# A change to a kernel

A Trainium2 kernel in Tile. Each change is traced through the code before it is run; then its result is given, and at the end why.

## The inputs

From the reference program:

~~~python
D_MODEL = 1024
BATCH = 1
SEQ = 256
DEPTH = 1
DEC_BATCH = 8
DEC_SEQ = 4
PAST_LEN = 2048
PAGE_SIZE = 128
D_CONV = D_MODEL // 2
CONV_WIDTH = 31
D_SSM = D_MODEL // 2
SSM_GROUP = 16
SSM_GROUPS = D_SSM // SSM_GROUP
SSM_STATE = 64
N_EXPERTS = 32
TOP_K = 4
D_FF = D_MODEL
SWIGLU_LIMIT = 7.0
SWIGLU_ALPHA = 1.702
DT_MIN = 1e-3
DT_MAX = 1e-1
LN_EPS = 1e-5
DN_ALPHA = (2 * DEPTH) ** 0.25
DN_BETA = (8 * DEPTH) ** -0.25
IN_COLS = 2 * D_CONV + D_SSM + 2 * D_MODEL
kernel_name = "gated_conv_s5_moe_decoder_step"
_first_inputs = setup_inputs
_narrow_inputs = setup_inputs
~~~

The reference program's inputs, by name, type and shape:

~~~text
x_prompt: float32 [1, 256, 1024]
x_sample: float32 [8, 4, 1024]
state_conv: float32 [1, 8, 30, 512]
state_ssm_re: float32 [1, 8, 32, 64]
state_ssm_im: float32 [1, 8, 32, 64]
c_prompt: float32 [1, 1024]
c_sample: float32 [8, 1024]
w_ada: float32 [1, 1024, 6144]
b_ada: float32 [1, 6144]
w_in: float32 [1, 1024, 3584]
b_in: float32 [1, 3584]
w_dw: float32 [1, 31, 512]
b_dw: float32 [1, 512]
conv_ln_g: float32 [1, 512]
conv_ln_b: float32 [1, 512]
w_pw: float32 [1, 512, 1024]
b_pw: float32 [1, 1024]
lam_re: float32 [1, 32, 64]
lam_im: float32 [1, 32, 64]
log_dt: float32 [1, 32]
b_re: float32 [1, 32, 64, 16]
b_im: float32 [1, 32, 64, 16]
c_re: float32 [1, 32, 16, 64]
c_im: float32 [1, 32, 16, 64]
d_skip: float32 [1, 32, 16]
w_sv: float32 [1, 512, 1024]
b_sv: float32 [1, 1024]
w_sg: float32 [1, 512, 1024]
b_sg: float32 [1, 1024]
w_out: float32 [1, 1024, 1024]
b_out: float32 [1, 1024]
ln1_g: float32 [1, 1024]
ln1_b: float32 [1, 1024]
w_router: float32 [1, 1024, 32]
b_router: float32 [1, 32]
w1: float32 [1, 32, 1024, 2048]
b1: float32 [1, 32, 2048]
w2: float32 [1, 32, 1024, 1024]
b2: float32 [1, 32, 1024]
ln2_g: float32 [1, 1024]
ln2_b: float32 [1, 1024]
~~~

## The kernel

This version passes the check below. Parts that the changes do not touch are left out, as marked.

~~~python
import concourse.bass as bass
from concourse import mybir
F32 = mybir.dt.float32
I32 = mybir.dt.int32
U32 = mybir.dt.uint32
BF16 = mybir.dt.bfloat16
F32R = mybir.dt.float32r
AF = mybir.ActivationFunctionType
ALU = mybir.AluOpType
PSUM = bass.MemoryType.PSUM
P = 128
LEAD, KEEP = 3, 2
# ... lines 13 to 16 left out
b2 o3 b3 k n1 o4 n2 o5 n3 o6 n4 o7 h0 p0 p1 p2 p3 p4 p5 p6 p7 p8 p9 h1""".split()
MED = {"hh0": 0, "mg0": 0, "hh1": 1, "mg1": 1, "cb": 2, "mgh0": 2, "cs": 3, "mgh1": 3, "bb": 4, "H0": 4, "ge": 4, "sq": 4,
       "vh": 4, "xsq0": 4, "H1": 5, "yh": 5, "xa0": 5, "zs": 6, "rs": 6, "xa1": 6, "U": 7, "sv2": 7,
       "xsq1": 7, "b1m": 2, "v": 8, "hm0": 8, "scr": 7, "r4": 9, "yx": 9, "hm1": 9}
SLOTS = 16
SBUF = 212 * 1024 - 4352
# ... lines 23 to 29 left out
class Mem:
    def __init__(self, nc, size):
        nc.alloc_sbuf_tensor("sbuf", (P, size // 4), F32, side="right")
        self.nc, self.base, self.size, self.n = nc, nc.sbuf_top, size, 0
    def at(self, off, shape, dt, name):
        self.n += 1
        return self.nc.alloc_sbuf_tensor_at(f"{name}.{self.n}", list(shape), dt, offset=self.base + off)[:]
class Region:
    def __init__(self, mem, lo, hi):
        self.mem, self.lo, self.hi, self.tags = mem, lo, hi, {}
    def take(self, size):
        o = self.lo
        self.lo += -(-size // 32) * 32
        assert self.lo <= self.hi, (self.lo, self.hi)
        return o
    def reserve(self, tag, size, bufs=1):
        if tag not in self.tags:
            self.tags[tag] = [self.take(size) for _ in range(bufs)]
        return self.tags[tag]
    def tile(self, shape, dt, name, tag=None, bufs=1):
        size = 2 if dt == BF16 else 4
        for n in shape[1:]:
            size *= n
        o = self.reserve(tag or name, size, bufs)
        o.append(o.pop(0))
        return self.mem.at(o[-1], shape, dt, name)
class Slots:
    def __init__(self, mem, offs, words):
        self.mem, self.ready, self.words, self.held = mem, list(offs), words, {}
    def get(self, name, at=0):
        assert self.ready and name not in self.held, (name, list(self.held))
        self.held[name] = self.ready.pop(self.ready.index(at) if at else 0)
        return self.view(name, name)
    def view(self, name, new, lo=0, n=None):
# ... lines 64 to 70 stand in the diff
    def psum(name, bufs=4, tag="mm"):
        return pm.tile([P, 512], F32, tag=tag, bufs=bufs, name=name)
    def tr(name):
        return psum(name, 3, "tr")
    def small(shape, name, dt=F32, r=fp):
        return r.tile(shape, dt, name)
    o = fp.take(2240)
    early, late = (Region(fp.mem, o, o + 2240) for _ in range(2))
    def med(name, shape=(4, 288), low=None):
        n = 1
        for d in shape:
            n *= d
        t = (ms.view(name, low) if low else ms.get(name, mo[MED[name]]))[:, 0:n]
# ... lines 84 to 89 stand in the diff
        nc.scalar.copy(hi.bitcast(F32R), x)
        e.tensor_tensor(lo.bitcast(F32R), x, hi, op=ALU.subtract)
    def on(key, least="V"):
        return {"V": V, "G": g, "A": nc.scalar}[ON.get(key, least)]
    def cp(key, out, in_, least="A"):
        e = on(key, least)
        (e.copy if e is nc.scalar else e.tensor_copy)(out, in_)
    def wsplit(name, x, half, k, e):
        hi = fp.tile([P, 1024], F32, tag="hi", bufs=3, name=f"{name}h{half}")
        lo = wr.view(name, f"{name}l{half}", 1024 * half, 1024)
        split(x[:, 1024 * half:1024 * half + 1024], hi, lo, e)
        return [y.rearrange("p (k n) -> p k n", k=k) for y in (hi, lo)]
    def mm3(out, w, x, ks=None):
        n = len(w)
        for k in ks or range(n):
            (wh, wl), (xh, xl) = ([a.bitcast(F32R) for a in p] for p in (w[k], x[k]))
            nc.tensor.matmul(out, wh, xh, start=k == 0, stop=False)
            nc.tensor.matmul(out, wh, xl, start=False, stop=False)
            nc.tensor.matmul(out, wl, xh, start=False, stop=k == n - 1)
    def tp(out, in_):
        n = in_.shape[0]
        nc.tensor.transpose(out, in_, ident[0:n, 0:n])
    q = nc.scalar
    g = nc.gpsimd
    V = nc.vector
    tt = V.tensor_tensor
    pk = small([P, 396], "pk")
    nc.sync.dma_start(pk, A["params"][:, 608:1004])
    wada = []
    def load_ada0(k):
        wada.append(slot(f"wada0_{k}"))
        nc.sync.dma_start(wada[k], A["w_ada"][0, k * P:(k + 1) * P, 0:2048])
    for k in range(2):
        load_ada0(k)
    pb = slot("pb")
# ... lines 125 to 131 stand in the diff
    vt = pk[:, 136:272]
    off, n = {}, 0
    for nm, w in (("b_ada", 48), ("b_in", 28), ("b_dw", 4), ("conv_ln_g", 4), ("conv_ln_b", 4), ("b_pw", 8),
                  ("b_sv", 8), ("b_sg", 8), ("b_out", 8), ("ln1_g", 8), ("ln1_b", 8)):
        off[nm] = n
        n += w
    wd = pk[:, 272:396].rearrange("p (k j) -> p k j", k=31)
    bre, bim = (pb[:, 256 * i:256 + 256 * i].rearrange("p (a c) -> p a c", a=16) for i in range(2))
    ct = pb[:, 512:1024].rearrange("p (i a c) -> p i a c", i=2, a=16)
    h0 = pb[:, 1024:1280].rearrange("p (i a s) -> p i a s", i=2, a=16)
    def vcol(n, j):
        return vt[:, off[n] + j:off[n] + j + 1]
    def vcols(n, k=8):
        return vt[:, off[n]:off[n] + k]
    sg9 = small([P, 72], "sg9", r=early)
    nc.scalar.activation(sg9, cTr, AF.Sigmoid)
    cT = small([P, 8, 32], "cT")
# ... lines 149 to 155 left out
    def mod_end(gi, m):
# ... lines 157 to 160 left out
        tt(o.rearrange("p (c i) s -> p c i s", c=4), pt.rearrange("p (i c s) -> p c i s", i=4, c=4)[:, :, :, 0:9],
           vt[:, 16 * gi:16 * gi + 16].rearrange("p (c i) -> p c i", c=4).unsqueeze(3).to_broadcast([P, 4, 4, 9]), op=ALU.add)
        return o
    pm0 = psum("mod0", 1, "md")
    for k in range(7):
        mod_k(pm0, k, wada[k])
        wr.free(f"wada0_{k}")
# ... lines 168 to 174 left out
    V.tensor_scalar(kq, th, 0.15915494309189535, MAGIC, op0=ALU.mult, op1=ALU.add)
    V.tensor_scalar(kq, kq, MAGIC, None, op0=ALU.subtract)
# ... lines 177 to 179 left out
    V.tensor_scalar(ut, th, 0.15915494309189535, None, op0=ALU.mult)
    def frac(x, tmp):
        V.tensor_scalar(tmp, x, MAGIC, None, op0=ALU.add)
        V.tensor_scalar(tmp, tmp, MAGIC, None, op0=ALU.subtract)
# ... lines 184 to 195 left out
    nc.scalar.activation(ang, ang, AF.Sin, scale=TWO_PI)
# ... lines 197 to 215 left out
    tt(fr, fr, den.unsqueeze(1).to_broadcast([P, 2, 16]), op=ALU.mult)
    bbt = med("bb", (4, 16, 16))
    bb, b1_, b2_ = bbt[:, 0:2], bbt[:, 2], bbt[:, 3]
    def bc16(x):
        return x.unsqueeze(2).to_broadcast([P, 16, 16])
# ... lines 221 to 228 left out
    o = fp.take(8192)
    c0 = fp.mem.at(o, [P, 2, 16, 32], F32, "c0")
    bq = fp.mem.at(o + 4096, [P, 2, 16, 32], F32, "bq")
    late2 = Region(fp.mem, o, o + 8192)
    ms.get("s4a", mo[8])
    ms.get("s4b", mo[9])
    scr4 = ms.view("s4a", "scr4", 0, 2048)
# ... lines 236 to 238 left out
    G = ((slice(0, 64), slice(0, 16)), (slice(64, 128), slice(16, 32)))
    for rr, cc in G:
# ... lines 241 to 243 left out
    for s in range(3):
# ... lines 245 to 249 left out
        for rr, cc in G:
# ... lines 251 to 254 left out
    io64 = iotaj[:, 0:64].unsqueeze(1).to_broadcast([P, 16, 64])
    ttab = scr4.rearrange("p (i a n) -> p i a n", i=2, a=16)
    tt(csn[:, 1], io64, u4.unsqueeze(2).to_broadcast([P, 16, 64]), op=ALU.mult)
    V.tensor_scalar(csn[:, 0], csn[:, 1], 0.25, None, op0=ALU.add)
    frac(csn, ttab)
    nc.scalar.activation(tab, tab, AF.Sin, scale=TWO_PI)
    ms.free("bb")
    H = [med(f"H{i}", (16, 73)) for i in range(2)]
    for i in range(2):
        nc.gpsimd.memset(H[i][:, :, 0:1], 0.0)
        nc.scalar.copy(H[i][:, :, 64:72], h0[:, i])
# ... lines 266 to 277 left out
    def make_cl(k):
        if k == 0:
            for rr, cc in G:
# ... lines 281 to 288 left out
        for i in range(2):
            on(f"C{k}{i}", "G").tensor_tensor(cld[i][:, :, k - 1], s4[:, i, o], s4[:, i, o + 1], op=ALU.subtract)
    hh = [med(f"hh{i}") for i in range(2)]
    mod_k(pm0, 7, wada[7])
    wr.free("wada0_7")
    m = h512("mods0")
    nc.scalar.copy(m, pm0)
    md0 = mod_end(0, m)
    def weights():
        for nm in ORDER:
# ... lines 299 to 306 left out
            elif s == "o" and j % 2 == 0:
                for n in ("sg", "sv"):
# ... lines 309 to 314 left out
    for nm in ORDER:
# ... lines 316 to 320 left out
    halves = list(weights())
    for i, (nm, n, b, *_) in enumerate(halves):
        if (n, b) not in seen:
            seen.add((n, b))
            loads.append((i - LEAD, 0, n, b))
    loads.sort(key=lambda x: x[0:2])
    loads = [x[2:] for x in loads]
    loaded, kept = {}, [0]
    def pump(n=None, b=None):
        while loads and (len(wr.ready) > KEEP or n and (n, b) not in loaded):
            m, i = loads.pop(0)
            t = loaded[m, i] = slot(f"{m}{i}")
            nc.sync.dma_start(t, A[m][i] if m != "w_ada" else A[m][0, i % 8 * P:(i % 8 + 1) * P, i // 8 * 2048:(i // 8 + 1) * 2048])
        return loaded.get((n, b))
    ws, todo, half = {}, iter(halves), {}
    def ahead(n=1):
        for _ in range(n):
            x = next(todo, None)
            if x:
                nm, n_, b, h, k = x
                ws[nm] = wsplit(f"{n_}{b}", pump(n_, b), h, k, on(nm, "G" if nm[0] in "po" else "V")) + [f"{n_}{b}"]
    def used(j):
        n = ws.pop(j)[2]
        half[n] = half.get(n, 0) + 1
# ... lines 345 to 365 stand in the diff
            ps = psum(f"mod{gi}", 1, "md")
            for k in range(8):
                mod_k(ps, k, pump("w_ada", 8 * gi + k))
                wr.free(f"w_ada{8 * gi + k}")
                if k < 7:
                    yield
            m = h512(f"mods{gi}")
            nc.scalar.copy(m, ps)
            yield
            md[gi] = mod_end(gi, m)
            yield
    steps = mod_steps()
    def proj(nm, x=hx, ps=None, ks=None):
        ps = ps or psum(f"z{nm}")
        h, l, _ = ws[nm]
        mm3(ps[:, 0:288], [(h[:, k], l[:, k]) for k in range(8)], x, ks)
        if not ks or 7 in ks:
# ... lines 383 to 385 left out
    cb = med("cb", (4, 286))
    cs = med("cs", (4, 8, 34))
    g.memset(cb[:, :, 0:30], 0.0)
    scr = med("scr", (4, 240))
    q.dma_start(scr, A["scT"])
    g.tensor_copy(cs[:, :, :, 0:30], scr.rearrange("p j (s w) -> p j s w", s=8))
    ms.free("scr")
    zs = med("zs")
    U = med("U", (16, 72))
    X = {}
# ... lines 396 to 401 left out
    def st_W(n):
        for x in X[f"w{n}"]:
            w_out(*x)
        if n == 3:
            wr.free("Qre", "Qim")
    def st_C(k):
        make_cl(k)
        if k == 4:
            wr.free("pb")
            ms.free("s4a", "s4b")
    def st_U(r):
        for s in range(4):
            o = U.rearrange("p (j r) n -> p r j n", r=4)[32 * s:32 * s + 32, r]
            i_ = zs.rearrange("p j (n s) -> p s j n", s=4)[32 * r:32 * r + 32, s]
            cp(f"U{r}{s}", o, i_, "G" if s % 2 else "A")
    def st_g(j):
        pg = proj(f"g{j}")
        X["sg"] = h512(f"sgl{j}")[:, 0:288]
        nc.scalar.activation(X["sg"], pg, AF.Sigmoid, bias=vcol("b_in", 4 + j))
        ahead()
    def st_a(j):
        pa, sg = proj(f"a{j}"), X["sg"]
        V.scalar_tensor_tensor(cb[:, j, 30:286], pa[:, 0:256], vcol("b_in", j), sg[:, 0:256], op0=ALU.add, op1=ALU.mult)
        V.scalar_tensor_tensor(cs[:, j, :, 30:34], pa[:, 256:288].rearrange("p (s i) -> p s i", i=4), vcol("b_in", j),
                               sg[:, 256:288].rearrange("p (s i) -> p s i", i=4), op0=ALU.add, op1=ALU.mult)
        ahead()
    def st_e(_):
        g.dma_start(O["conv_s"], cs[:, :, :, 4:34])
        g.dma_start(O["conv_p"], cb[:, :, 256:286])
    v = []
    def vt_(j):
        if not v:
            v.append(med("v"))
# ... lines 435 to 441 left out
    def conv1(j, n):
        for k in range(31):
            t = fp.tile([P, n, 256], F32, tag="tap", bufs=2, name=f"tap{k}") if k else vt_(slice(j, j + n))
            for i in range(n):
                nc.scalar.activation(t[:, i], cb[:, j + i, k:k + 256], AF.Identity, scale=wd[:, k, j + i:j + i + 1],
                                     bias=0.0 if k else vcol("b_dw", j + i))
            if k:
                g.tensor_tensor(vt_(slice(j, j + n)), vt_(slice(j, j + n)), t, op=ALU.add)
            yield
    taps = {"D": (x for j in range(2) for x in conv2(j)), "A": conv1(2, 2)}
# ... lines 452 to 454 left out
    def st_A(n):
        for _ in range(n):
            next(taps["A"], None)
    vs = small([P, 4, 8, 4], "vs")
    def st_x(i):
# ... lines 460 to 463 left out
        w = wd[:, :, i].unsqueeze(1).unsqueeze(1).to_broadcast([P, 8, 4, 31])
        on(f"x{i}", "G").tensor_tensor(t, c, w, op=ALU.mult)
    def st_X(i):
        t = X[f"x{i}"][:, 0:992].rearrange("p (s i k) -> p s i k", s=8, i=4)
        V.tensor_reduce(vs[:, i], t, axis=mybir.AxisListType.X, op=ALU.add)
        wr.free(f"win{i}")
# ... lines 470 to 475 left out
    def st_q(j):
        ps = proj(f"q{j}")
        nc.scalar.activation(gt(j), ps, AF.Sigmoid, bias=vcol("b_in", 12 + j))
        ahead()
        X["gates"] = X.get("gates", 0) + 1
        if X["gates"] == 16:
            ms.free("hh0", "hh1")
# ... lines 483 to 485 left out
    def st_S(n):
# ... lines 487 to 498 left out
        sl = slice(a0, a0 + na)
# ... lines 500 to 505 left out
        if n == 2:
            wr.free("W0", "W1")
# ... lines 508 to 510 left out
    after = (slice(1, 64), slice(0, 63)), (slice(72, 73), slice(63, 64))
    def st_r(_):
        X["r4"] = med("r4", (16, 64)).rearrange("p a n -> p (a n)")
        r4v = X["r4"].rearrange("p (a n) -> p a n", a=16)
        nc.scalar.copy(r4v, mag[:, 3].unsqueeze(2).to_broadcast([P, 16, 64]))
        g.memset(r4v[:, :, 0:1], 0.0)
    def st_R(n):
        wv, tv = X["wrov"], X["tmrv"]
        if n == 0:
            on("R00", "G").tensor_tensor(wv[:, 0], wv[:, 0], tv[:, 0], op=ALU.add)
            on("R01").tensor_tensor(wv[:, 1], wv[:, 1], tv[:, 1], op=ALU.subtract)
            scan(1)
        elif n == 1:
            on("R10", "G").tensor_tensor(tv[:, 0], wv[:, 1], csn[:, 1], op=ALU.mult)
            scan(0)
            on("R11").tensor_tensor(tv[:, 1], wv[:, 1], csn[:, 0], op=ALU.mult)
            ms.free("r4")
        elif n == 2:
            for i in range(2):
                for o, m in after:
                    on(f"R2{i}", "V" if i else "G").tensor_tensor(H[i][:, :, o], wv[:, 0, :, m], csn[:, i, :, m], op=ALU.mult)
        else:
            for i, op in ((1, ALU.add), (0, ALU.subtract)):
                for o, m in after:
                    on(f"R3{i}").tensor_tensor(H[i][:, :, o], H[i][:, :, o], tv[:, i, :, m], op=op)
            wr.free("wro", "tmr")
    def st_F(_):
# ... lines 538 to 541 left out
        hs0, hs1 = H[0][:, :, 64:72], H[1][:, :, 64:72]
        b8 = [Lr[:, 3].unsqueeze(2).to_broadcast([P, 16, 8]), Li[:, 3].unsqueeze(2).to_broadcast([P, 16, 8])]
# ... lines 544 to 549 left out
        for i in range(2):
            g.tensor_tensor(fs[:, i, :, 1:9], f1[:, i], ssm[:, i], op=ALU.add)
            g.tensor_copy(fs[:, i, :, 0:1], H[i][:, :, 72:73])
        q.dma_start(O["states"], fs)
    def st_L(i):
        clt.append(slot(f"CL{i}").rearrange("p (a k c) -> p a k c", k=4, a=16))
        g.memset(clt[i], 0.0)
        for n, (rr, cc) in enumerate(G):
            cp(f"L{i}{n}", clt[i][rr, :, :, cc], cld[i][rr])
        if i:
            wr.free("CLd")
    def st_t(_):
# ... lines 562 to 564 left out
        tt(X["dg"], ident[0:32, 0:32].unsqueeze(1).to_broadcast([32, 16, 32]), dsk.unsqueeze(2).to_broadcast([32, 16, 32]), op=ALU.mult)
    def st_T(_):
        ps, T, dg = psum("T"), X["T"], X["dg"]
        pv = ps.rearrange("p (j q) -> p j q", j=4)
        for j in range(4):
            for n in range(5):
                for r in range(4):
                    o, a = pv[32 * r:32 * r + 32, j], 4 * j + r
# ... lines 573 to 580 left out
        for s in range(4):
            for r in range(4):
                cp(f"T{r}{s}", T.rearrange("p (j r) q -> p r j q", r=4)[32 * s:32 * s + 32, r, :, 32 * s:P],
                   pv[32 * r:32 * r + 32, :, 0:P - 32 * s], "V" if s % 2 else "A")
    def st_y(r):
        if r == 0:
            X["yx"] = med("yx")
        ps = psum(f"y{r}")[:, 0:288].rearrange("p (j n) -> p j n", j=4)
        for j in range(4):
            a = 4 * j + r
            nc.tensor.matmul(ps[:, j], X["T"][:, a], U[:, a], start=True, stop=False)
            for i in range(2):
                nc.tensor.matmul(ps[:, j], clt[i][:, a].rearrange("p k c -> p (k c)"), H[i][:, a, 0:72], start=False, stop=i == 1)
        for s in range(4):
            cp(f"y{r}{s}", X["yx"].rearrange("p j (n s) -> p s j n", s=4)[32 * r:32 * r + 32, s], ps[32 * s:32 * s + 32],
               "A" if s % 2 else "V")
        if r == 3:
            wr.free("T", "CL0", "CL1")
# ... lines 599 to 618 stand in the diff
        h, l, _ = ws[f"{nm}{j - j % 2}"]
        c = slice(j % 2 * P, j % 2 * P + P)
        ps = psum(f"{nm}{j}")
        mm3(ps[:, 0:288], [(h[:, k, c], l[:, k, c]) for k in range(4)], x)
        if j % 2:
            used(f"{nm}{j - 1}")
# ... lines 625 to 631 stand in the diff
    lga = small([P, 16], "lga")
    def st_M(_):
        g1c, a2, b2 = md[1][:, 0:8], md[2][:, 0:8], md[1][:, 8:16]
        X.update(g1c=g1c, a2=a2, b2=b2)
        g.tensor_tensor(gb, g1c, vcols("b_out").unsqueeze(2).to_broadcast(b9), op=ALU.mult)
        g.tensor_scalar(a2, a2, 1.0, None, op0=ALU.add)
        g.tensor_tensor(t9, a2, vcols("ln1_b").unsqueeze(2).to_broadcast(b9), op=ALU.mult)
        g.tensor_tensor(b2, b2, t9, op=ALU.add)
        g.tensor_tensor(a2, a2, vcols("ln1_g").unsqueeze(2).to_broadcast(b9), op=ALU.mult)
        g.tensor_scalar(lga[:, 0:8], vcols("ln1_g"), ALPHA, None, op0=ALU.mult)
        g.tensor_scalar(lga[:, 8:16], vcols("ln1_b"), ALPHA, None, op0=ALU.mult)
    def b84(x, h):
        return x[:, 4 * h:4 * h + 4, 1:9].unsqueeze(3).to_broadcast([P, 4, 8, 4])
    def smp(x):
# ... lines 646 to 660 stand in the diff
    def st_E(_):
        st_D(100)
        st_A(100)
        fp.tags["hi"].insert(0, min(fp.tags["tap"]))
        ms.free("cb", "cs")
        X["on512"] = small([P, P], "on512", r=late2)
        g.memset(X["on512"], 1.0 / 512.0)
        g.tensor_tensor(v[0][:, :, 256:288].rearrange("p j (s i) -> p j s i", i=4), vs,
                        vcols("b_dw", 4).unsqueeze(2).unsqueeze(3).to_broadcast([P, 4, 8, 4]), op=ALU.add)
    def st_b(i):
        if i == 0:
            X["bs"] = slot("b1s")[0:32]
            nc.sync.dma_start(X["bs"], A["b1"][0])
        bs, bm = X["bs"], h512(f"bm{i}")[0:32, 0:256].bitcast(BF16)
        c = slice(512 * i, 512 * i + 512)
        for n, o in enumerate((b1h[0:32, c], bm)):
            cp(f"b{i}{n}", o, bs[:, c])
            if n:
                cp(f"b{i}2", b1h[32:64, c], bs[:, c])
            on(f"B{i}{n}", "G").tensor_tensor(bs[:, c], bs[:, c], o, op=ALU.subtract)
        cp(f"b{i}3", b1h[64:96, c], bs[:, c])
        if i == 3:
            wr.free("b1s")
# ... lines 684 to 686 left out
    def st_i(_):
        wrt = X["wrt"] = small([P, 8, 32], "wrt", r=late2)
        q.dma_start(wrt, A["w_router"][0].rearrange("(k p) e -> p k e", p=P))
        X["brt"] = small([P, 32], "brt", r=late)
        q.dma_start(X["brt"], A["b_router"].to_broadcast([P, 32]))
        X["tri"] = small([P, P], "tri", r=late2)
        q.dma_start(X["tri"], A["params"][:, 480:608])
    def st_I(_):
# ... lines 695 to 697 left out
        X["h2b"] = fp.tile([P, 2, 1024], F32, "h2b", "tab")
        X["bb"] = [b2[:, :, 0:1].to_broadcast([P, 8, P]), small([P, 8, 32], "b2s", r=late2)]
        g.tensor_copy(X["bb"][1].rearrange("p k (s i) -> p k s i", i=4), b2[:, :, 1:9].unsqueeze(3).to_broadcast([P, 8, 8, 4]))
        g.tensor_tensor(X["wrp"], X["wrt"], a2[:, :, 0:1].to_broadcast([P, 8, 32]), op=ALU.mult)
# ... lines 702 to 713 left out
    def st_n(i):
        if i == 0:
# ... lines 716 to 718 left out
            for c in (slice(0, 2), slice(2, 4)):
                tt(v[0][:, c], v[0][:, c], pmn[:, 0:288].unsqueeze(1).to_broadcast([P, 2, 288]), op=ALU.subtract)
            X["sq"] = med("sq")
            nc.scalar.activation(X["sq"], v[0], AF.Square)
        elif i == 1:
            pvr = psum("var")
            for j in range(4):
                nc.tensor.matmul(pvr[:, 0:288], X["on512"], X["sq"][:, j], start=j == 0, stop=j == 3)
            ms.free("sq")
            rs = X["rs"] = med("rs", (1, 288))[:, 0]
            nc.scalar.activation(rs, pvr[:, 0:288], AF.Sqrt, bias=cst["eps"])
        elif i == 2:
            V.reciprocal(X["rs"], X["rs"])
            X["sv2"] = med("sv2")
            for h in range(2):
                c = slice(2 * h, 2 * h + 2)
                on(f"n2{h}").tensor_tensor(v[0][:, c], v[0][:, c], X["rs"].unsqueeze(1).to_broadcast([P, 2, 288]), op=ALU.mult)
            ms.free("rs")
        elif i == 3:
            for j in range(4):
                nc.scalar.activation(X["sv2"][:, j], v[0][:, j], AF.Sigmoid, scale=vcol("conv_ln_g", j), bias=vcol("conv_ln_b", j))
# ... lines 740 to 752 stand in the diff
        g2 = h512("g2")[0:72, 0:P]
        nc.scalar.copy(g2, ps[0:72, 0:P])
        nc.sync.dma_start(modd.rearrange("s (c p) -> c s p", c=8), g2)
# ... lines 756 to 769 stand in the diff
        V.scalar_tensor_tensor(gt(j), pc, vcol("b_pw", j), gt(j), op0=ALU.add, op1=ALU.mult)
        on(f"p{j}").tensor_tensor(mg(j), mg(j), gt(j), op=ALU.add)
        xp = X["xa"][j // 4][:, j % 4, 0:256]
        nc.scalar.activation(xp, xp, AF.Identity, scale=ALPHA, bias=gb[:, j, 0:1])
        if j == 7:
            ms.free("v", "vh")
            wr.free("gt0", "gt1", "gt2")
    do = {n[3:]: f for n, f in locals().items() if n.startswith("st_")}
    for nm in ORDER:
        do[nm[0]](int(nm[1:] or 0))
# ... lines 780 to 786 stand in the diff
    def mean_mm(j):
        nc.tensor.matmul(pmu[:, 0:288], on1k, xa[j // 4][:, j % 4], start=j == 0, stop=j == 7)
    first = [psum(f"zo{j}") for j in range(3)]
    for ks in (range(0, 4), range(4, 6), range(6, 8)):
        for j in range(3):
            proj(f"o{j}", mp, first[j], ks)
    for j in range(8):
        ps = first[j][:, 0:288] if j < 3 else proj(f"o{j}", mp)
        ahead()
        xj = xa[j // 4][:, j % 4]
        V.scalar_tensor_tensor(xj[:, 0:256], ps[:, 0:256], g1c[:, j, 0:1], xj[:, 0:256], op0=ALU.mult, op1=ALU.add)
        ts = late.tile([P, 8, 4], F32, tag="ts", bufs=2, name=f"ts{j}")
        xs = xj[:, 256:288].rearrange("p (s i) -> p s i", i=4)
        tt(ts, ps[:, 256:288].rearrange("p (s i) -> p s i", i=4), g1c[:, j, 1:9].unsqueeze(2).to_broadcast([P, 8, 4]), op=ALU.mult)
        tt(xs, xs, ts, op=ALU.add)
        if j:
            mean_mm(j - 1)
    mean_mm(7)
    ms.free("mg0", "mg1", "mgh0", "mgh1")
    sq = [med(f"xsq{i}") for i in range(2)]
    hm = [med(f"hm{i}") for i in range(2)]
    pvr, plg = psum("var1"), psum("lg")
    nc.scalar.activation(rsc, ones[:, 0:3], AF.Sqrt)
    g.memset(h2[32:64, 2], 0.0)
    g.memset(h2[64:128, 2], 0.0)
# ... lines 812 to 814 left out
    pr, sa = slice(0, 256), slice(256, 288)
    for c in range(4):
        h, o = c // 2, 2 * (c % 2)
        x = xa[h][:, o:o + 2]
        tt(x, x, pmu[:, 0:288].unsqueeze(1).to_broadcast([P, 2, 288]), op=ALU.subtract)
        nc.scalar.activation(sq[h][:, o:o + 2], x, AF.Square)
        if c % 2:
            quads(plg, [wrp[:, 4 * h + i] for i in range(4)], xa, h, pr)
            quads(pvr, [on1k[:, 0:32]] * 4, sq, h, slice(0, 288))
            tt(smp(hm[h]), smp(xa[h]), b84(a2, h), op=ALU.mult)
# ... lines 825 to 830 left out
    for i, r in enumerate((cst["pm32"][:, 0:1], cst["pm32"])):
# ... lines 832 to 834 left out
    nc.scalar.activation(rsc[:, 0:2], ps[:, 96:98], AF.Sqrt, bias=cst["eps"])
    nc.scalar.activation(rsc[0:32, 2:3], ps[0:32, 98:99], AF.Sqrt, bias=cst["eps"][0:32])
    V.reciprocal(rsc, rsc)
    for t in range(3):
        V.scalar_tensor_tensor(lgt[0:M[t], t], ps[0:M[t], 32 * t:32 * t + 32], rsc[0:M[t], t:t + 1], lgb[0:M[t], t], op0=ALU.mult, op1=ALU.add)
    for j in range(8):
        y, z = hm[j // 4][:, j % 4, 0:256], xa[j // 4][:, j % 4, 0:256]
# ... lines 842 to 845 left out
    def to_rows(t, h):
# ... lines 847 to 849 left out
        c = slice(512 * h, 512 * h + 512)
        if t < 2:
            V.scalar_tensor_tensor(h2[:, t, c], ps, rsc[:, t:t + 1], h2b[:, 0, c], op0=ALU.mult, op1=ALU.add)
        else:
            nc.scalar.mul(h2[0:m, t, c], ps[0:m], rsc[0:m, t:t + 1])
            g.tensor_tensor(h2[0:m, t, c], h2[0:m, t, c], h2b[0:m, 1, c], op=ALU.add)
# ... lines 856 to 864 left out
    tt(oh, iotaj[:, 0:32].unsqueeze(1).unsqueeze(3).to_broadcast([P, 3, 32, 4]),
       tf8[:, :, 0:4].unsqueeze(2).to_broadcast([P, 3, 32, 4]), op=ALU.is_equal)
    V.tensor_reduce(msk, oh, axis=mybir.AxisListType.X, op=ALU.add)
    for rr in (slice(32, 64), slice(64, 128)):
# ... lines 869 to 874 left out
    nc.tensor.matmul(ps[:, 1:3], ones, msk[:, 0:1].to_broadcast([P, 2, 32]), start=False, stop=False)
    nc.tensor.matmul(ps[:, 2], ones, msk[:, 1], start=False, stop=True)
    V.tensor_copy(cnt[32:33], ps[32:33, 2])
    V.scalar_tensor_tensor(posm, ps, 1.0, msk, op0=ALU.add, op1=ALU.mult)
    V.tensor_scalar(posm, posm, -1.0, None, op0=ALU.add)
# ... lines 880 to 882 left out
    tt(ex, tv8[:, :, 0:4], tv8[:, :, 0:1].to_broadcast([P, 3, 4]), op=ALU.subtract)
    nc.scalar.activation(ex, ex, AF.Exp)
    nc.scalar.activation(rsc[32:64, 2:3], ones[32:64, 0:1], AF.Sigmoid)
    sm = small([P, 3, 1], "sm", r=late)
    V.tensor_reduce(sm, ex, axis=mybir.AxisListType.X, op=ALU.add)
    V.reciprocal(sm, sm)
    tt(ex, ex, sm.to_broadcast([P, 3, 4]), op=ALU.mult)
    tt(oh, oh, ex.unsqueeze(2).to_broadcast([P, 3, 32, 4]), op=ALU.mult)
    V.tensor_reduce(comb, oh, axis=mybir.AxisListType.X, op=ALU.add)
    for rr in (slice(32, 64), slice(64, 128)):
        V.memset(comb[rr, 2], 0.0)
    return xa, lga
def moe(tc, sb, wring, pm, ident, iotaj, h2, comb, posm, cnt, b1s3, sel, acc, accs, w1, w2, tail, pre):
# ... lines 896 to 898 left out
    ys2 = [sb.tile([P, 1024], F32, bufs=1, tag=f"ys{i}", name=f"ys{i}") for i in range(2)]
    atp = [sb.tile([P, 256], F32, bufs=1, tag=f"at{i}", name=f"at{i}") for i in range(4)]
# ... lines 901 to 925 left out
    def onehot(e, p):
        nm = f"_{e}_{p}"
        s = sx if p else sb.tile([P, 3, 64], F32, tag="S", bufs=2, name=f"S{nm}")
        nc.vector.tensor_tensor(s, iotaj[:, p * 64:p * 64 + 64].unsqueeze(1).to_broadcast([P, 3, 64]),
                                posm[:, :, e:e + 1].to_broadcast([P, 3, 64]), op=ALU.is_equal)
        return s
    def gather_mm(e, p, s):
        nm = f"_{e}_{p}"
        g = pm.tile([P, 512], F32, tag="m", bufs=2, name=f"ga{nm}")
        for t in range(3):
            for c in range(2):
                nc.tensor.matmul(g[64 * c:64 * c + 64, :], s[:, t, :], h2[:, t, c * 512:c * 512 + 512],
# ... lines 938 to 942 left out
    def gather_tr(e, p, gs):
        nm = f"_{e}_{p}"
        ht = htx[p % 2] if p else htp[e % 2]
        tp = pm.tile([P, 4, P], F32, tag="m", bufs=2, name=f"gt{nm}")
# ... lines 947 to 951 left out
    def ff1(e, js, ht, fill):
        nm = f"_{e}_{js[0]}_{len(js)}"
        gu = [pm.tile([P, 512], F32, tag="gu", bufs=4, name=f"gu{nm}_{j}") for j in js]
        for g in gu:
            for c in range(4):
                nc.tensor.matmul(g[32 * c:32 * c + 32, :].rearrange("p (u n) -> p u n", u=2),
                                 sel[0:96, e:e + 1].to_broadcast([96, 32]), b1v[0:96, :, c, :],
# ... lines 959 to 969 left out
        for j, g in zip(js, gu):
            g1 = sb.tile([P, 256], F32, tag="g1", bufs=2, name=f"g1{nm}_{j}")
            nc.vector.tensor_scalar_min(g1, g[:, 0:256], 7.0)
            sg = sb.tile([P, 256], F32, tag="sg", bufs=2, name=f"sg{nm}_{j}")
            nc.scalar.activation(sg, g1, AF.Sigmoid, scale=1.702)
# ... lines 975 to 977 left out
            nc.vector.tensor_tensor(acts[:, j, :], u1, sg, op=ALU.mult)
    def act_tr(e, p):
        for j in (2 * p, 2 * p + 1)[:NB - 2 * p]:
            tp = pm.tile([P, 512], F32, tag="m", bufs=2, name=f"at_{e}_{j}")
            for h in range(2):
                nc.tensor.transpose(tp[:, h * P:h * P + P], acts[:, j, h * P:h * P + P], ident)
            at = atp[j % 4]
            nc.vector.tensor_copy(at[:, 0:P], tp[:, 0:P])
            nc.scalar.copy(at[:, P:256], tp[:, P:256])
    def ff2(e, js, ys, r0, fill):
        nm = f"_{e}_{js[0]}_{len(js)}"
        y = [pm.tile([P, 512], F32, tag="gu", bufs=4, name=f"y{nm}_{j}") for j in js]
# ... lines 990 to 999 left out
        for b in range(len(js)):
            for c in range(4):
                f = nc.scalar.copy if c % 2 == 0 else nc.vector.tensor_copy
                r = r0 + 32 * b
                f(ys[r:r + 32, c * 256:c * 256 + 256], y[b][32 * c:32 * c + 32, 0:256])
    def gates_a(es, p):
        nm = f"_{es[0]}_{p}"
        W = 64 * len(es)
        g = gx if p else sb.tile([P, 3, 2, 64], F32, tag="G", bufs=1, name=f"G{nm}")
        g = g[:, :, 0:len(es), :]
        bc = [P, 3, len(es), 64]
        io = iotaj[:, p * 64:p * 64 + 64].unsqueeze(1).unsqueeze(1).to_broadcast(bc)
        nc.vector.tensor_tensor(g, io, posm[:, :, es[0]:es[-1] + 1].unsqueeze(3).to_broadcast(bc), op=ALU.is_equal)
        nc.vector.tensor_tensor(g, g, comb[:, :, es[0]:es[-1] + 1].unsqueeze(3).to_broadcast(bc), op=ALU.mult)
        return g
    def gates_b(es, p, g):
        nm = f"_{es[0]}_{p}"
        W = 64 * len(es)
        gp = pm.tile([P, 512], F32, tag="m", bufs=2, name=f"gp{nm}")
# ... lines 1019 to 1023 left out
    def scatter(nm, gst, ys, W):
        for t in range(2):
            for n in range(2):
                sc = pm.tile([P, 512], F32, tag="sc", bufs=2, name=f"sc{nm}_{t}_{n}")
                nc.tensor.matmul(sc, gst[0:W, t * P:t * P + P], ys[0:W, n * 512:n * 512 + 512], start=True, stop=True)
                a = acc[:, t, n * 512:n * 512 + 512]
                nc.vector.tensor_tensor(a, a, sc, op=ALU.add)
        ss = pm.tile([P, 512], F32, tag="sc", bufs=2, name=f"ss{nm}")
        for c in range(4):
            nc.tensor.matmul(ss[32 * c:32 * c + 32, 0:256], gst[0:W, 256:288], ys[0:W, c * 256:c * 256 + 256],
# ... lines 1034 to 1051 left out
    def ph2(e, reg, p, ys, r0, fill, gst):
        one, two = [2 * p], [2 * p, 2 * p + 1]
        def end(n):
            if p > 0:
                scatter(f"_{e}_{p}_{n}", gst, ys, 32 * n)
        if 2 * p + 1 == NB:
            ff2(e, one, ys, r0, fill)
            end(1)
            return
        with tc.If(reg <= 64 * p + 32) as cmp:
            ff2(e, one, ys, r0, fill)
            end(1)
        with cmp.Else():
            with tc.If(reg <= 64 * p + 64) as cmp2:
                ff2(e, two, ys, r0, fill)
                end(2)
            with cmp2.Else():
# ... lines 1069 to 1072 left out
                ff2(e, two, ys, r0, fill2)
# ... lines 1074 to 1076 left out
    with tc.manual_schedule(engines={ENG.PE, ENG.DVE, ENG.Activation}):
        ht = gather_tr(0, 0, gather_mm(0, 0, onehot(0, 0)))
        for e in range(NE):
            reg = nc.values_load(cnt[32:33, e:e + 1], engines=engs, min_val=0, max_val=288)
# ... lines 1081 to 1096 left out
            if e % 2 == 1:
                gst = gates_b([e - 1, e], 0, ga)
            act_tr(e, 0)
            ph2(e, reg, 0, ys2[(e // 2) % 2], 64 * (e % 2), None if last else {2: lambda: gather_tr(e + 1, 0, gs)}, None)
            ht = htp[(e + 1) % 2]
            done(e, range(8, 12))
        scatter("_l", gst, ys2[(NE // 2 - 1) % 2], P)
    return wt.get(NE, [])
def kernel_body(tc, A, O, ring):
    nc = tc.nc
    mem = Mem(nc, SBUF)
    cp = Region(mem, 0, 33 * 1024 + 512)
    with tc.tile_pool(name="dram", bufs=1, space=bass.MemoryType.DRAM) as dr:
        cc = cp.tile([P, 480], F32, name="consts")
        nc.scalar.dma_start(cc, A["params"][:, 0:480])
        ones = cp.tile([P, P], F32, name="ones")
        nc.vector.memset(ones, 1.0)
        eps = cp.tile([P, 1], F32, name="eps")
# ... lines 1115 to 1121 stand in the diff
        cnt = cp.tile([P, 32], I32, name="cnt")
        sel = cp.tile([P, 32], BF16, name="sel")
        nc.vector.tensor_copy(sel, cc[:, 448:480])
        rsc = cp.tile([P, 3], F32, name="rsc")
        b1h = cp.tile([P, 2048], BF16, name="b1h")
        modd = dr.tile([9, 1024], F32, name="modd")
        x1d = dr.tile([288, 1024], F32, name="x1d")
        wr = Slots(mem, [cp.take(0) + 8192 * i for i in range(ring)], 2048)
        o = cp.lo + 8192 * ring
        fp, sb = Region(mem, o, SBUF), Region(mem, o, SBUF)
        mo = [fp.take(4672) for _ in range(4)]
        fp.reserve("hi", 4096, 3)
        fp.reserve("tap", 2048, 2)
        m6 = [fp.take(4672) for _ in range(6)]
        mo += [m6[i] for i in (0, 4, 5, 1, 2, 3)]
        fp.reserve("tab", 8192)
# ... lines 1138 to 1144 stand in the diff
                                 ("at0", 1024, 1), ("at1", 1024, 1), ("at2", 1024, 1), ("at3", 1024, 1)):
                sb.reserve(tag, size, n)
            assert sb.lo <= m6[4], (sb.lo, m6)
            sb.lo = m6[4]
            for tag in ("ys0", "ys1"):
                sb.reserve(tag, 4096)
            sb.reserve("accs", 1024)
            sb.lo = m6[5] + 4672
            acc = sb.tile([P, 2, 1024], F32, name="acc")
            accs = sb.tile([P, 256], F32, name="accs")
            ysx = sb.tile([64, 1024], F32, name="ysx0", tag="ysx")
            wr.get("b2s", wr.ready[-1])
            b2s = wr.view("b2s", "b2", 0, 1024)[0:32]
            nc.sync.dma_start(b2s, A["b2"][0])
            ident = cst["ident"]
            def pre():
                ps = pm.tile([P, 512], F32, tag="sc", bufs=2, name="rsb")
                dg = wr.view("b2s", "dg", 1312, 384).rearrange("p (t n) -> p t n", t=3)
                for t in range(3):
                    m = P if t < 2 else 32
                    nc.vector.tensor_scalar(dg[0:m, t, 0:m], ident[0:m, 0:m], rsc[0:m, t:t + 1], None, op0=ALU.mult)
                    nc.tensor.matmul(ps[:, t * P:t * P + m], ones[0:m], dg[0:m, t, 0:m], start=True, stop=True)
                for j in range(8):
                    x = xa[j // 4][:, j % 4]
                    nc.vector.tensor_tensor(x, x, ps[:, 0:288], op=ALU.mult)
                    nc.gpsimd.tensor_scalar(x, x, lga[:, j:j + 1], lga[:, 8 + j:9 + j], op0=ALU.mult, op1=ALU.add)
                for t in range(3):
                    m = P if t < 2 else 32
                    y = acc[:, t] if t < 2 else ysx[0:32]
                    for h in range(2):
                        ps = pm.tile([P, 512], F32, tag="m", bufs=2, name=f"tx{t}_{h}")
                        for i in range(4):
                            nc.tensor.transpose(ps[0:m, i * P:i * P + P], xa[h][:, i, t * P:t * P + m], ident)
                        nc.scalar.copy(y[:, 512 * h:512 * h + 512], ps[0:m])
                    nc.scalar.dma_start(x1d[t * P:t * P + m], y)
                ps = pm.tile([P, 512], F32, tag="m", bufs=2, name="cbt")
                for t in range(3):
                    nc.tensor.transpose(ps[0:32, t * P:t * P + P], comb[:, t, :], ident)
                cbt = wr.view("b2s", "cbts", 1024, 288)[0:32]
                nc.scalar.copy(cbt, ps[0:32, 0:288])
                for t in range(2):
                    for n in range(2):
                        ps = pm.tile([P, 512], F32, tag="sc", bufs=2, name=f"b2_{t}_{n}")
                        nc.tensor.matmul(ps, cbt[:, t * P:t * P + P], b2s[:, n * 512:n * 512 + 512], start=True, stop=True)
                        nc.scalar.copy(acc[:, t, n * 512:n * 512 + 512], ps)
                ps = pm.tile([P, 512], F32, tag="sc", bufs=2, name="b2_s")
# ... lines 1191 to 1194 left out
                wr.free("b2s")
            def tail_g2(t):
                nc.sync.dma_start(t[:, 0], modd[0:1, 0:1024].to_broadcast([P, 1024]))
                nc.sync.dma_start(t[0:32, 1], modd[1:9, 0:1024].unsqueeze(1).to_broadcast([8, 4, 1024]))
            def tail_ln(t):
                nc.sync.dma_start(t[:, 0], A["ln2_g"].to_broadcast([P, 1024]))
                nc.sync.dma_start(t[:, 1], A["ln2_b"].to_broadcast([P, 1024]))
# ... lines 1202 to 1205 left out
            g2t, lnt, xt, xst = moe(tc, sb, wr, pm, ident, cst["iota"], h2, comb, posm, cnt, b1h, sel, acc, accs,
                           A["w1"][0], A["w2"][0], [tail_g2, tail_ln, tail_x, tail_xs], pre)
            yp = O["y_prompt"].rearrange("b (t p) d -> p (b t) d", p=P)
            for t in (2, 0, 1):
# ... lines 1210 to 1212 left out
                else:
                    s = wr.get("accS")[0:32, 0:1024]
                    for c in range(4):
                        nc.scalar.copy(s[:, c * 256:c * 256 + 256], accs[32 * c:32 * c + 32, :])
                V = nc.vector
# ... lines 1218 to 1229 left out
                if t < 2:
                    nc.sync.dma_start(yp[:, t], s)
                else:
                    nc.sync.dma_start(O["y_sample"].rearrange("s i d -> (s i) d"), s)
# ... lines 1234 to 1238 left out
def _layout(I):
# ... lines 1240 to 1263 left out
    L['xT'] = x.T.reshape(8, 128, 288).transpose(1, 0, 2)
# ... lines 1265 to 1277 left out
def kernel(**inputs):
# ... lines 1279 to 1283 left out
    arrays, A, O = {}, {}, {}
    for name, a in _layout({n: np.asarray(v) for n, v in inputs.items()}).items():
        arrays[f"in_{name}_dram"] = a
        A[name] = nc.dram_tensor(f"in_{name}_dram", a.shape, mybir.dt.from_np(a.dtype), kind="ExternalInput").ap()
    for name, shape in _OUT:
        O[name] = nc.dram_tensor(f"out_{name}_dram", shape, F32, kind="ExternalOutput").ap()
    with _tile.TileContext(nc) as tc:
        kernel_body(tc, A, O, _RING)
    r = _run(nc, [arrays], core_ids=[0])
    return _unlayout({name: r.results[0][f"out_{name}_dram"] for name, _ in _OUT})
~~~

## The check

Each version is built for the chip and then run in the instruction-level simulator with its race detector on. The run must end, and the outputs must be finite and agree with the reference within bounds. A version can fail by a data race, a semaphore race, a deadlock, NaN or inf, wrong values, a read of memory that it has not written, or a refusal by the build. The simulator fills memory that was never written with NaN and refuses most reads of bytes that still belong to an earlier tile. Tile gives a tile its slot at its first write; tiles of one tag take their slots in the order in which the code first writes them, while other ready work may be reordered; a deadlock over slots is found when the kernel is built. The race detector takes semaphore waits and drains, with what follows from them, as order. Queue order serves between TensorE's matmuls and transposes, except in the row-tile case below; on another engine it does not order a compute instruction's write after an earlier compute instruction's read, whatever the distance. It also counts as data races, when nothing orders them, two engines on one PSUM bank and 32-partition quadrant, reads included; two matmuls from different row tiles of one tiling mode into one bank and quadrant; and two Pool instructions in which different Q7 cores both read or both write the same 16 partitions, the cores being counted from each operand's start partition. A wait on an engine's compute instruction covers its earlier compute instructions. Most reads of SBUF or PSUM bytes last written under another tensor's name are refused, padding included.

## Change 1, to the kernel above

~~~diff
--- before.py
+++ after.py
@@ -64,7 +64,7 @@
         return self.mem.at(self.held[name] + 4 * lo, (P, n or self.words), F32, new)
     def free(self, *names):
         self.ready += [self.held.pop(n) for n in names]
-def front(tc, A, O, cst, wr, mo, ms, fp, pm, hT, hl, h2, comb, posm, cnt, modd, rsc, b1h):
+def front(tc, A, O, cst, wr, mo, ms, fp, pm, hp, hl, h2, comb, posm, cnt, modd, rsc, b1h):
     nc = tc.nc
     ident, iotaj, ones = cst["ident"], cst["iota"], cst["ones"]
     slot = wr.get
@@ -84,6 +84,8 @@
         if len(shape) == 2:
             return t.rearrange("p (a b) -> p a b", a=shape[0])
         return t.rearrange("p (a b c) -> p a b c", a=shape[0], b=shape[1])
+    def part(name, new, i, n):
+        return ms.view(name, f"{new}{i}", 288 * n * i, 288 * n).rearrange("p (a b) -> p a b", a=n)
     def h512(name):
         return fp.tile([P, 512], F32, tag="sg", bufs=2, name=name)
     def split(x, hi, lo, e=nc.vector):
@@ -125,7 +127,8 @@
     nc.sync.dma_start(pb[:, 0:1280], A["params"][:, 1004:])
     for k in range(2, 8):
         load_ada0(k)
-    nc.sync.dma_start(hT, A["xT"])
+    for i in range(4):
+        nc.sync.dma_start(hp[i], A["xT"][:, 2 * i:2 * i + 2])
     cTr = pk[:, 0:72]
     lre, lim, ldt = (pk[:, 72 + 16 * i:88 + 16 * i] for i in range(3))
     dsk = pk[0:32, 120:136]
@@ -345,21 +348,21 @@
         if half[n] == 2:
             wr.free(n)
     V.tensor_scalar(md0[:, 8:16], md0[:, 8:16], 1.0, None, op0=ALU.add)
-    hs = hT[:, :, 256:288].rearrange("p k (s i) -> p k s i", i=4)
-    for h in (slice(0, 4), slice(4, 8)):
-        for op, o in ((ALU.mult, 8), (ALU.add, 0)):
-            g.tensor_tensor(hs[:, h], hs[:, h], md0[:, o + h.start:o + h.stop, 1:9].unsqueeze(3).to_broadcast([P, 4, 8, 4]), op=op)
+    for h in range(4):
+        hs = hp[h][:, :, 256:288].rearrange("p k (s i) -> p k s i", i=4)
+        for op, o in ((ALU.mult, 8 + 2 * h), (ALU.add, 2 * h)):
+            g.tensor_tensor(hs, hs, md0[:, o:o + 2, 1:9].unsqueeze(3).to_broadcast([P, 2, 8, 4]), op=op)
     for k in range(10):
         if k < 8:
-            x = hT[:, k, 0:256]
+            x = hp[k // 2][:, k % 2, 0:256]
             if k % 2 == 0:
                 V.tensor_scalar(x, x, md0[:, 8 + k, 0:1], md0[:, k, 0:1], op0=ALU.mult, op1=ALU.add)
             else:
                 nc.scalar.activation(x, x, AF.Identity, scale=md0[:, 8 + k, 0:1], bias=md0[:, k, 0:1])
         if k % 2 and k > 2:
-            c = slice(k - 3, k - 1)
-            split(hT[:, c], hh[(k - 3) // 4][:, (k - 3) % 4:(k - 3) % 4 + 2], hl[:, c])
-    hx = [(hh[k // 4][:, k % 4], hl[:, k]) for k in range(8)]
+            n = (k - 3) // 2
+            split(hp[n], hh[n // 2][:, n % 2 * 2:n % 2 * 2 + 2], hl[n])
+    hx = [(hh[k // 4][:, k % 4], hl[k // 2][:, k % 2]) for k in range(8)]
     md = {}
     def mod_steps():
         for gi in (1, 2):
@@ -599,20 +602,21 @@
             ms.free("U", "H0", "H1", "zs")
     def st_G(i):
         if i == 0:
-            X["ge"], X["yh"], X["yl"] = med("ge"), med("yh"), med("yx", low="yl")
+            X["ge"], X["yh"] = med("ge"), med("yh")
+            X["yl"] = [part("yx", "yl", h, 2) for h in range(2)]
         c = slice(2 * (i % 2), 2 * (i % 2) + 2)
-        ge, yx = X["ge"], X["yx"]
+        ge, yx, yl = X["ge"][:, c], X["yx"][:, c], X["yl"][i % 2]
         if i < 2:
             if ON.get(f"G{i}") == "A":
-                nc.scalar.activation(ge[:, c], yx[:, c], AF.Square)
+                nc.scalar.activation(ge, yx, AF.Square)
             else:
-                V.tensor_tensor(ge[:, c], yx[:, c], yx[:, c], op=ALU.mult)
-            on(f"H{i}").tensor_scalar(ge[:, c], ge[:, c], 0.044715, 1.0, op0=ALU.mult, op1=ALU.add)
-            on(f"J{i}").tensor_tensor(ge[:, c], ge[:, c], yx[:, c], op=ALU.mult)
-            nc.scalar.activation(ge[:, c], ge[:, c], AF.Sigmoid, scale=1.5957691216057308)
+                V.tensor_tensor(ge, yx, yx, op=ALU.mult)
+            on(f"H{i}").tensor_scalar(ge, ge, 0.044715, 1.0, op0=ALU.mult, op1=ALU.add)
+            on(f"J{i}").tensor_tensor(ge, ge, yx, op=ALU.mult)
+            nc.scalar.activation(ge, ge, AF.Sigmoid, scale=1.5957691216057308)
         else:
-            on(f"G{i}").tensor_tensor(yx[:, c], yx[:, c], ge[:, c], op=ALU.mult)
-            split(yx[:, c], X["yh"][:, c], X["yl"][:, c], on(f"H{i}"))
+            on(f"G{i}").tensor_tensor(ge, yx, ge, op=ALU.mult)
+            split(ge, X["yh"][:, c], yl, on(f"H{i}"))
         if i == 3:
             ms.free("ge")
     def proj4(nm, j, x):
@@ -625,7 +629,7 @@
             ahead()
         return ps[:, 0:288]
     def mg(j):
-        return X["mg"][j // 4][:, j % 4]
+        return X["mg"][j][:, 0]
     b9 = [P, 8, 9]
     t9 = small([P, 8, 9], "t9")
     gb = small([P, 8, 9], "gb")
@@ -646,15 +650,16 @@
         return x[:, :, 256:288].rearrange("p j (s i) -> p j s i", i=4)
     def st_o(j):
         if j == 0:
-            X["mg"] = [None, None]
-            X["yp"] = [(X["yh"][:, k], X["yl"][:, k]) for k in range(4)]
+            X["mg"] = []
+            X["ys"] = [(X["yh"][:, k], X["yl"][k // 2][:, k % 2]) for k in range(4)]
         if j % 4 == 0:
-            X["mg"][j // 4] = med(f"mg{j // 4}")
-        pg = proj4("sg", j, X["yp"])
+            med(f"mg{j // 4}")
+            X["mg"] += [part(f"mg{j // 4}", f"mp{j // 4}", i, 1) for i in range(4)]
+        pg = proj4("sg", j, X["ys"])
         sg = h512(f"sgs{j}")[:, 0:288]
         nc.scalar.activation(sg, pg, AF.Sigmoid, bias=vcol("b_sg", j))
         on(f"z{j}", "G").tensor_tensor(sg, sg, gt(8 + j), op=ALU.mult)
-        pv = proj4("sv", j, X["yp"])
+        pv = proj4("sv", j, X["ys"])
         V.scalar_tensor_tensor(mg(j), pv, vcol("b_sv", j), sg, op0=ALU.add, op1=ALU.mult)
         if j == 7:
             ms.free("yx", "yh")
@@ -740,13 +745,15 @@
             for j in range(4):
                 on(f"n3{j}").tensor_scalar(v[0][:, j], v[0][:, j], vcol("conv_ln_g", j), vcol("conv_ln_b", j), op0=ALU.mult, op1=ALU.add)
         else:
-            vh, vl = med("vh"), med("v", low="vl")
+            vh = med("vh")
+            vl = [part("v", "vl", h, 2) for h in range(2)]
             for h in range(2):
                 c = slice(2 * h, 2 * h + 2)
-                on(f"n4{h}").tensor_tensor(v[0][:, c], v[0][:, c], X["sv2"][:, c], op=ALU.mult)
-                split(v[0][:, c], vh[:, c], vl[:, c], on(f"n5{h}"))
+                z = X["sv2"][:, c]
+                on(f"n4{h}").tensor_tensor(z, v[0][:, c], z, op=ALU.mult)
+                split(z, vh[:, c], vl[h], on(f"n5{h}"))
             ms.free("sv2")
-            X["vp"] = [(vh[:, k], vl[:, k]) for k in range(4)]
+            X["vp"] = [(vh[:, k], vl[k // 2][:, k % 2]) for k in range(4)]
     def st_k(_):
         ps = tr("g2")
         tp(ps[0:72, 0:P], md[2][:, 8:16].rearrange("p c s -> p (c s)"))
@@ -756,14 +763,14 @@
     def st_p(j):
         if j == 0:
             X["mgh"] = [med(f"mgh{i}") for i in range(2)]
-            X["mgl"] = [med(f"mg{i}", low=f"mgl{i}") for i in range(2)]
+            X["mgl"] = [part(f"mg{i // 4}", f"mgl{i // 4}", i % 4, 1)[:, 0] for i in range(8)]
             xa = X["xa"] = [med(f"xa{i}") for i in range(2)]
             for h in range(2):
                 nc.sync.dma_start(xa[h], A["xT"][:, 4 * h:4 * h + 4])
                 g.tensor_scalar(smp(xa[h]), smp(xa[h]), ALPHA, None, op0=ALU.mult)
                 g.tensor_tensor(smp(xa[h]), smp(xa[h]), b84(gb, h), op=ALU.add)
         if j > 1:
-            split(mg(j - 2), X["mgh"][(j - 2) // 4][:, (j - 2) % 4], X["mgl"][(j - 2) // 4][:, (j - 2) % 4], on(f"l{j}"))
+            split(mg(j - 2), X["mgh"][(j - 2) // 4][:, (j - 2) % 4], X["mgl"][j - 2], on(f"l{j}"))
         if j > 7:
             return
         pc = proj4("pw", j, X["vp"])
@@ -780,7 +787,7 @@
         pump()
     xa, wrt, wrp, brt, tri, h2b, g1c, a2, mgh, mgl = (X[n] for n in (
         "xa", "wrt", "wrp", "brt", "tri", "h2b", "g1c", "a2", "mgh", "mgl"))
-    mp = [(mgh[k // 4][:, k % 4], mgl[k // 4][:, k % 4]) for k in range(8)]
+    mp = [(mgh[k // 4][:, k % 4], mgl[k]) for k in range(8)]
     on1k = small([P, P], "on1k", r=late2)
     g.memset(on1k, 1.0 / 1024.0)
     pmu = psum("mu", 1, "md")
@@ -1115,7 +1122,7 @@
         nc.vector.memset(eps, EPS)
         cst = {"ident": cc[:, 0:128], "iota": cc[:, 128:448], "pm32": cc[:, 448:480], "ones": ones, "eps": eps}
         o = cp.take(12288)
-        hT, hl = (mem.at(o, [P, 8, 288], F32, n) for n in ("hT", "hl"))
+        hp, hl = ([mem.at(o + 2304 * i, [P, 2, 288], F32, f"{n}{i}") for i in range(4)] for n in ("hp", "hl"))
         h2 = mem.at(o, [P, 3, 1024], F32, "h2")
         comb = cp.tile([P, 3, 32], F32, name="comb")
         posm = cp.tile([P, 3, 32], F32, name="posm")
@@ -1138,7 +1145,7 @@
         ms = Slots(mem, mo, 1168)
         with tc.tile_pool(name="fps", bufs=1, space=PSUM) as pm:
             with tc.manual_schedule(engines={ENG.PE, ENG.DVE, ENG.Activation, ENG.Pool}):
-                xa, lga = front(tc, A, O, cst, wr, mo, ms, fp, pm, hT, hl, h2, comb, posm, cnt, modd, rsc, b1h)
+                xa, lga = front(tc, A, O, cst, wr, mo, ms, fp, pm, hp, hl, h2, comb, posm, cnt, modd, rsc, b1h)
         with tc.tile_pool(name="mps", bufs=1, space=PSUM) as pm:
             wr.ready += [sb.take(8192) for _ in range(SLOTS - ring)]
             for tag, size, n in (("acts", 9216, 1), ("S", 768, 2), ("gs", 2048, 1), ("ht0", 2048, 1), ("ht1", 2048, 1),
~~~

### Trace

1. The hunks, in order.
- `front` takes `hp` in place of `hT`.
- New helper `part`: a freshly named view of words `288*n*i` onward, `288*n` long, in a held `ms` slot.
- One load of `xT` becomes four, into `hp[0..3]`.
- The modulation and `split` now index `hp`, `hl[n]` and `hh`; `hx` is rebuilt.
- `st_G`: `yl` becomes two parts of slot `yx`; the product goes to `ge`, and `split` reads `ge`.
- `mg(j)` indexes eight parts.
- `st_o`: `mg` parts named `mp..`; key `yp` renamed `ys`.
- `st_n(4)`: `vl` becomes two parts of slot `v`; the product goes to `sv2`.
- `st_p`: `mgl` becomes eight parts; its `split` and `mp` are reindexed.
- `kernel_body`: `hp` and `hl` are four tensors each at `o + 2304 * i`; the call is updated.
No PSUM tile, pool tag or semaphore line changes.

2. Do the new tensors fit? Each `hp[i]` holds 2 × 288 × 4 = 2304 bytes, at offsets 0, 2304, 4608 and 6912, ending at 9216. That is the extent of the old `hT`, inside `cp.take(12288)`. `part` with n = 2 gives words 0–575 and 576–1151. With n = 1, i = 3, it gives 864–1151. The slot has 1168 words, so every view ends inside it. SBUF use does not grow.

3. Do the loads fill `hp`? `A["xT"][:, 2*i:2*i+2]` has shape [128, 2, 288], equal to `hp[i]`. Trips 0 to 3 cover chunks 0–1 up to 6–7. Each is a plain fp32 load on the sync queue, following the `load_ada0` loads. DMA completion order is not issue order, but each reader names the `hp[i]` it needs and Tile derives its wait from that write.

4. Is the modulation indexed as before? Sample columns: h = 0 multiplies by `md0[:, 8:10]` and adds `md0[:, 0:2]`; h = 3 uses 14:16 and 6:8. These are scale 8+k and shift k for k = 2h and 2h+1. All operands are SBUF and start at partition 0, legal for GpSimd, with each core on its own partitions. Prompt columns: k = 0 gives `hp[0][:, 0]`, k = 5 gives `hp[2][:, 1]`, k = 7 gives `hp[3][:, 1]`.

5. Do the splits follow their writers? k = 3, 5, 7, 9 give n = 0, 1, 2, 3. `hp[0]` was modulated at k = 0 and 1; `hp[3]` at k = 6 and 7. The hi targets are `hh[0][:, 0:2]`, `hh[0][:, 2:4]`, `hh[1][:, 0:2]` and `hh[1][:, 2:4]`, the same as the old formula. `hx[5]` is `(hh[1][:, 1], hl[2][:, 1])`, chunk 5 in both halves.

6. Does `hl[n]` overwrite `hp[n]` too early? `split` copies `x` to `hi` on ScalarE, then `tensor_tensor(lo, x, hi)` reads `hi`. So the write of `hl[n]` waits on the ScalarE copy, the other reader of `hp[n]`. The subtract reads `hp[n]` and writes the same bytes element for element. `hp[n]` is not named after its split in the printed lines, and `hl[n+1]` lies on other bytes, so writing `hl[0]` leaves `hp[1]` readable.

7. `st_G`. At i = 0, `yl` becomes views `yl0` and `yl1` of slot `yx`, with no write yet. i = 0 and 1 fill `ge[:, 0:2]` and `ge[:, 2:4]` from `yx`. At i = 2, `ge = yx * ge` on columns 0:2, then `split` writes `yh[:, 0:2]` and `yl0` over words 0–575 of `yx`. Is that write ordered after the reads of `yx[:, 0:2]`? It reads `ge`, which the product wrote while reading `yx`. The earlier `yx` reads precede the Sigmoid that the product consumes. At i = 3, `yx[:, 2:4]` is words 576–1151, still last written as `yx` by `st_y`; `yl1` takes those words only afterwards. The values equal the old product, since multiplication is unchanged and only the destination moved.

8. Is `ge` freed too early now that the splits read it? `ms.free("ge")` stands after the i = 3 split. Slot 4 passes to `sq` or a later name, on bytes that ScalarE and the subtract engine read. `Slots.free` only edits a list and emits no wait, so the order rests on Tile tracking the overlapped bytes across names. The new reads are traced before the free, so they stand in the access history when the next writer is traced. Where `sq` falls in `ORDER` is in lines left out.

9. `st_o`. At j = 0, `med("mg0")` claims slot 0 and four views `mp00..mp03` are appended. At j = 4, `mp10..mp13` become entries 4–7. `mg(5)` is `X["mg"][5][:, 0]`, words 288–575 of slot `mg1`, shape [128, 288]. Its first access is the write by `scalar_tensor_tensor(mg(j), pv, ...)`, so it is written under its own name before `st_p` reads it. `ys[3]` is `(yh[:, 3], yl[1][:, 1])`, written at G3. The key `ys` appears in no other printed `X` line.

10. `st_n(4)`. At h = 0, `z = sv2[:, 0:2]`, written by the Sigmoid at i = 3, becomes `v * z`. `split` writes `vh[:, 0:2]` and `vl0` over words 0–575 of `v`. That write reads `z`, which follows the last read of `v[0][:, 0:2]`. At h = 1, the product reads words 576–1151 under the name `v`, untouched by `vl0`. `ms.free("sv2")` comes after both splits. Slot 7 next goes to `xsq1`, written by a Square of `xa[1]`. That depends on the out-projection, `mg`, the `pw` matmuls and thus `vh` and `vl`, so a data chain orders it after both reads of `z`.

11. `st_p`. At j = 0, `part("mg1", ...)` needs `held["mg1"]`; the old `med("mg1", low=...)` made the same lookup at the same point, so `o4` has run. Names are `mgl00..mgl13`. Trip j = 2 splits `mg(0)`, finished at p0, into `mgh[0][:, 0]` and `mgl[0]` on the same words 0–287. Trip j = 5 splits `mg(3)` and then adds into `mg(5)`. Trip j = 9 splits `mg(7)` and returns. Does an `mgl` write spoil a later `mg` read? `mgl[j-2]` covers only the bytes of `mg(j-2)`, and the later adds touch `mg(j)` with a higher index. The subtract waits on the ScalarE copy through `hi`. `mp[k]` pairs chunk k with `mgl[k]`, and all eight are written by p9.

12. Weighing. Indices, extents and values match the old version, and every new name is written before its first read. The riskiest new access is the write of `yl0` and `vl0` over bytes just read under another name. It is closed by `e.tensor_tensor(lo.bitcast(F32R), x, hi, op=ALU.subtract)`, which reads the product that consumed those bytes. The residual doubt is the reuse of slot 4 after `ge`, whose next writer's position is not printed. The forecast is a pass.

Verdict before the run: it passes the check (chance of passing: 84 in 100).

### Result

The version passed the check.

## Why change 1 passed

A near version read memory that it had not written, or went out of bounds:

~~~text
RuntimeError: Attempt to read data for sbuf tensor hp0.5_64 (id: 11) accessed memory that's potentially conflicting with
  - hT.4_63 (line 36, 
~~~

From that version to this one (the hunks that bear on the fault; 7 others are left out):

~~~diff
--- before.py
+++ after.py
@@ -128,5 +128,6 @@
     for k in range(2, 8):
         load_ada0(k)
-    nc.sync.dma_start(hT, A["xT"])
+    for i in range(4):
+        nc.sync.dma_start(hp[i], A["xT"][:, 2 * i:2 * i + 2])
     cTr = pk[:, 0:72]
     lre, lim, ldt = (pk[:, 72 + 16 * i:88 + 16 * i] for i in range(3))
@@ -1122,5 +1123,4 @@
         cst = {"ident": cc[:, 0:128], "iota": cc[:, 128:448], "pm32": cc[:, 448:480], "ones": ones, "eps": eps}
         o = cp.take(12288)
-        hT = mem.at(o, [P, 8, 288], F32, "hT")
         hp, hl = ([mem.at(o + 2304 * i, [P, 2, 288], F32, f"{n}{i}") for i in range(4)] for n in ("hp", "hl"))
         h2 = mem.at(o, [P, 3, 1024], F32, "h2")
~~~

The easiest place to break was the first read of the new tensors `hp[0..3]`. Each holds 2 × 288 × 4 = 2304 bytes at `o + 2304 * i`, together the 9216 bytes that `hT` covered.

The deciding rule comes from the check and the message: most reads of SBUF or PSUM bytes last written under another tensor's name are refused.

The near version kept `hT = mem.at(o, [P, 8, 288], F32, "hT")` and loaded it with `nc.sync.dma_start(hT, A["xT"])`, but read through `hp`. The bytes under `hp0` were therefore last written as `hT`, which matches the message: a read of `hp0.5_64` conflicting with `hT.4_63`. The message, as far as it is printed, does not name the reading instruction; the reader is likely the in-place `g.tensor_tensor(hs, hs, ...)` at h = 0, the first traced use of `hp[0]`.

This version drops `hT` and loads `nc.sync.dma_start(hp[i], A["xT"][:, 2 * i:2 * i + 2])` for i = 0 to 3, so every `hp[i]` is written whole under its own name before the modulation reads it. The single load also stood in the kernel before the change, where it was safe because its readers named `hT` too.

How the near version would behave on a chip is not run, and the simulator pass settles nothing about the chip.

The trace in hindsight. Step 3 decided it: each `hp[i]` gets its own load before its first read. Step 12 ranked the `yl0` and `vl0` writes riskiest, while the near run failed at a read of `hp0`, whose bytes had been loaded as `hT`.

Step 8 rested on left-out lines and on a guess about Tile's tracking across names. The printed order narrows it: `ge` is freed before `o0`, `sq` shares slot 4 and is held until `n1`, which follows `o3`, so `sq` is the next holder. The pass shows that the race detector found that reuse ordered in the simulator.

To carry over. When one aliased tensor is cut into separately named views of the same SBUF bytes, find for each new name the load or instruction that writes it under that name before its first read; where the load is left on the old name, the simulator refuses most reads under the new name even though the bytes coincide.
